# A change to a kernel

A Trainium2 kernel in raw Bass. Each change is traced through the code before it is run; then its result is given, and at the end why.

## The inputs

From the reference program:

~~~python
D_MODEL = 1024
BATCH = 1
SEQ = 256
DEPTH = 2
HEAD_DIM = 64
A_HEADS = D_MODEL // 256
B_HEADS = D_MODEL // 256
C_HEADS = D_MODEL // 128
A_WIDTH = A_HEADS * HEAD_DIM
B_WIDTH = B_HEADS * HEAD_DIM
C_WIDTH = C_HEADS * HEAD_DIM
D_MIX = A_WIDTH + B_WIDTH + C_WIDTH
CHUNK = 128
LN_EPS = 1e-5
RW_DECAY_LORA = 64
RW_A_LORA = 64
RW_GATE_LORA = 128
GN_EPS = 64e-5
C_KV_GROUPS = 2
C_Q_PER_GROUP = C_HEADS // C_KV_GROUPS
C_KV_WIDTH = C_KV_GROUPS * HEAD_DIM
CMP_BLOCK = 32
CMP_STRIDE = 16
CMP_HIDDEN = 2 * HEAD_DIM
SLC_BLOCK = 64
SLC_TOPK = 16
WINDOW = 512
Q_BLOCK = 128
NEG_INF = -1e30
FORCE = 1e4
ROPE_THETA = 500000.0
ROPE_DIM = HEAD_DIM // 4
D_FF = 2816
N_EXPERTS = 8
TOP_K = 2
PLE_DIM = 256
RMS_EPS = 1e-6
N_DENSE = (DEPTH + 1) // 2
N_MOE = DEPTH // 2
A_SIZES = (A_WIDTH, A_WIDTH)
B_SIZES = (B_WIDTH, B_WIDTH, B_WIDTH, RW_DECAY_LORA, RW_A_LORA, RW_GATE_LORA)
C_SIZES = (C_WIDTH,) + (C_KV_WIDTH,) * 6 + (3 * C_HEADS,)
A_COLS = 2 * A_WIDTH
NA_HEADS = 8
def setup_inputs(seed=0):
    out = dict(first_inputs(seed))
    for name, value in second_inputs(seed + 1).items():
        if name != "x":
            out[name + "_2"] = value
    return out
def setup_inputs(seed=0):
    import zlib
    import numpy as np
    out = dict(_drawn_inputs(seed))
    spreads = {}
    factors = {'b_gate_2': 8.0,
     'final_g_2': 7.627,
     'na_rpb_2': 12.928,
     'diff_lambda_2': 5.977,
     'diff_subln_g_2': 4.792,
     'gqa_sink_2': 8.0,
     'router_b': 3.525}
    for name, (base, spread) in spreads.items():
        noise = np.random.default_rng([zlib.crc32(name.encode()), seed]).standard_normal(out[name].shape)
        drawn = base * np.exp(spread * noise) if base else spread * noise
        out[name] = __import__('jax').numpy.asarray(drawn.astype(out[name].dtype))
    for name, factor in factors.items():
        out[name] = (out[name] * factor).astype(out[name].dtype)
    return out
~~~

## The kernel

This version passes the check below. Parts that the changes do not touch are left out, as marked.

~~~python
from contextlib import ExitStack
import math
import numpy as np
import concourse.bass as bass
from concourse import mybir
F32 = mybir.dt.float32
F32R = mybir.dt.float32r
I32 = mybir.dt.int32
ACT = mybir.ActivationFunctionType
ALU = mybir.AluOpType
AX = mybir.AxisListType
P = 128
DM = 1024
SEQ = 256
NBLK = SEQ // P
KT = DM // P
# ... lines 17 to 19 left out
CH = FT // 2
NE = 8
PLE = 256
NLAYER = 2
# ... lines 24 to 37 left out
SLAB = 2048
# ... lines 39 to 43 left out
    def __init__(self, nc, ctx, name, step=1):
        self.sem, self.base, self.step = ctx.enter_context(nc.semaphore(name)), 0, step
# ... lines 46 to 51 left out
        self.counter, self.base, self.names, self.at = counter, counter.base, list(names), 0
# ... lines 53 to 60 left out
    half, exact = 16, 8
# ... lines 62 to 124 left out
    def slab(self, n, inner):
        rows = SLAB // inner
        return self.ring[:, n % SLOTS, 0:rows * inner].rearrange("p (a b) -> p a b", b=inner)
    def loads_until(self, n):
        return sum(self.plan[m] is not None for m in range(n % SLOTS, n + 1, SLOTS))
    def arrived(self, n):
        return self.loaded[n % SLOTS].sem, 16 * self.loads_until(n)
    def load(self, sp, n, src=None):
        src = self.plan[n] if src is None else src
        sp.dma_start(self.ring[:, n % SLOTS, 0:src.shape[1]], src).then_inc(self.loaded[n % SLOTS].sem, 16)
    def stream(self, sp, name, used, stop=None):
        first, last = self.range[name]
        until = min(last + SLOTS, len(self.plan))
        if stop is not None:
            until = min(until, first + stop)
        if self.stop_at is not None:
            until = min(until, max(self.stop_at, last))
        while self.next < until:
            n = self.next
            if self.plan[n] is not None:
                if n - SLOTS >= first:
                    sp.wait_ge(*used(n - SLOTS - first))
                self.load(sp, n)
            self.next += 1
class Core:
    def __init__(self, nc, ctx, arg):
        self.nc, self.ctx, self.arg, self.count = nc, ctx, arg, 0
# ... lines 152 to 155 left out
        self.hnT = None
        self.cols1 = self.sb("cols1", [P, vec_width(VEC1)])
# ... lines 158 to 162 left out
        self.bank = [self.psum[:, 512 * i:512 * (i + 1)] for i in range(8)]
# ... lines 164 to 167 left out
        self.product, self.act_stored, self.dve_stored = sig("product"), sig("act_stored"), sig("dve_stored")
# ... lines 169 to 181 left out
        self.rope_step, self.bias_step = sig("rope_step"), sig("bias_step")
        self.scratch_io, self.moved = sig("scratch_io", 16), sig("moved", 16)
        self.ks_moved, self.kw_moved = sig("ks_moved", 16), sig("kw_moved", 16)
# ... lines 185 to 187 left out
    def tmp(self, ctx, name, shape, dt=F32):
        self.count += 1
        return ctx.enter_context(self.nc.sbuf_tensor(f"{name}_{self.count}", shape, dt))
    def new_hnT(self, ctx):
        self.hnT = self.tmp(ctx, "hnT", [P, KT, SEQ])
    def c(self, name):
        at, rows, width = CONST_AT[name]
        if at < KEPT_W:
            return self.const[0:rows, at:at + width]
        return self.const1[0:rows, at - KEPT_W:at - KEPT_W + width]
# ... lines 198 to 201 left out
    K.n_sums = n_parts
# ... lines 203 to 211 left out
VEC1 = [("g_mix", 8), ("g_ffn", 8), ("g_ple", 8), ("rw_mu", 8), ("rw_w0", 2), ("rw_a0", 2), ("rw_k_k", 2),
        ("rw_k_a", 2), ("rw_r_k", 2), ("nsa_cmp_pos", 16)]
VEC2 = [("norm_g_2", 24), ("b_gate_2", 24), ("diff_subln_g_2", 1)]
def vec_at(table, name, layer):
    at = 0
    for n, rows in table:
        if n == name:
            return NLAYER * at + layer * rows
        at += rows
    raise KeyError(name)
# ... lines 222 to 233 left out
    parts = {
        "ln": np.concatenate([over(get("gm_ln_g")), over(get("gm_ln_b"))], axis=1),
        "ws": get("gm_ws").transpose(2, 0, 1).reshape(P, RH * P),
        "lora_up": np.concatenate([get("rw_w_up"), get("rw_a_up")], axis=0),
        "g_up": get("rw_g_up"),
        "gn": np.concatenate(gn, axis=0),
# ... lines 240 to 244 left out
    return np.concatenate([parts[name] for name, _ in PARAMS], axis=1)
def row_to_all(t, offset, n, parts=P):
    return bass.AP(tensor=t.tensor, offset=offset, ap=[[0, parts], [1, n]])
def setup_stage(K, T):
    nc, arg, W = K.nc, K.arg, K.weights
# ... lines 250 to 258 left out
            sp.dma_start(K.cols1[:, :], arg["cols1"]).then_inc(K.inputs_in.sem, 16)
# ... lines 260 to 286 left out
    for dst, src in moves:
# ... lines 288 to 290 left out
    def __init__(self, K, ctx, gain_at, cols, banks, parts=None):
        self.K, self.banks, self.parts, self.n_sums = K, banks, parts, K.n_sums
# ... lines 293 to 296 left out
        at = SEQ if self.banks[kt] in self.banks[0:kt] else 0
        return self.K.bank[self.banks[kt]][:, at:at + SEQ]
    def sum(self, v):
        K = self.K
        K.nc.vector.tensor_reduce(self.stat[:, 0, :], K.sums[:, :, 0:self.n_sums], AX.X, ALU.add).then_inc(K.norm_summed.sem, 1)
    def root(self, a):
        K = self.K
# ... lines 304 to 307 left out
        K = self.K
# ... lines 309 to 311 left out
            K.nc.vector.tensor_scalar(self.diag[:, blk, :], K.c("ident"), self.stat[:, 2, blk:blk + 1], None,
                                      ALU.mult).then_inc(K.norm_diag.sem, 1)
    def turn(self, t, kt):
        K = self.K
        for k in range(kt):
            if self.banks[k] == self.banks[kt]:
                t.wait_ge(*K.norm_low(k + 1))
        for blk in range(NBLK):
            if kt == 0:
                t.wait_ge(*K.norm_diag(blk + 1))
            last = K.nc.tensor.matmul(self.out(kt)[:, blk * P:(blk + 1) * P], K.h[:, blk, kt * P:(kt + 1) * P],
                                      self.diag[:, blk, :], start=True, stop=True)
        last.then_inc(K.norm_turned.sem, 1)
    def high(self, a, kt):
        K = self.K
        a.wait_ge(*K.norm_turned(kt + 1))
        K.nc.scalar.activation(self.parts[0][:, kt, :], self.out(kt), ACT.Copy, scale=self.gain(kt)).then_inc(K.norm_high.sem, 1)
    def low(self, v, kt):
        K = self.K
        v.wait_ge(*K.norm_high(kt + 1))
        K.nc.vector.scalar_tensor_tensor(self.parts[1][:, kt, :], self.out(kt), self.gain(kt), as_f(self.parts[0][:, kt, :]),
                                         ALU.mult, ALU.subtract).then_inc(K.norm_low.sem, 1)
    def whole(self, a, kt):
        K = self.K
        a.wait_ge(*K.norm_turned(kt + 1))
        K.nc.scalar.activation(K.hnT[:, kt, :], self.out(kt), ACT.Copy, scale=self.gain(kt)).then_inc(K.norm_low.sem, 1)
    def ready(self, t, kt):
        t.wait_ge(*self.K.norm_low(kt + 1))
    def done(self):
        K = self.K
        for s, n in ((K.norm_summed, 1), (K.norm_root, 1), (K.norm_diag, NBLK), (K.norm_turned, KT), (K.norm_low, KT)):
            s.advance(n)
        if self.parts:
            K.norm_high.advance(KT)
def norm_rows_stage(K, rows, gain, at_sync):
    nc = K.nc
    ctx = ExitStack()
# ... lines 349 to 391 left out
def product3(nc, out, steps, ready=None):
    n = 3 * len(steps)
    j = 0
    for k, ((ah, al), (bh, bl)) in enumerate(steps):
        if ready:
            ready(k)
        for a, b in ((ah, bh), (ah, bl), (al, bh)):
            last = nc.tensor.matmul(out, a, b, start=(j == 0), stop=(j == n - 1))
            j += 1
    return last
class SplitSlabs:
    def __init__(self, K, ctx, name, used, slots=2, widths=None, tiles=None, places=None):
        self.K, self.used, self.widths, self.tiles = K, used, widths or {}, tiles or {}
        first, until = K.weights.range[name]
        self.places = [first + n for n in places or range(until - first)]
        self.count, self.slots = len(self.places), slots
        self.parts = [K.tmp(ctx, n, [P, slots, SLAB], F32R) for n in ("slab_high", "slab_low")]
# ... lines 409 to 417 left out
    def high(self, a, n):
        if n < self.count:
            a.wait_ge(*self.K.weights.arrived(self.places[n]))
            if n >= self.slots:
                a.wait_ge(*self.used(n - self.slots))
            for out, raw in zip(self.pieces(self.of(self.parts[0], n), n), self.pieces(self.raw(n), n)):
                self.K.nc.scalar.activation(out, raw, ACT.Copy).then_inc(self.K.split_hi.sem, 1)
    def low(self, v, n):
        if n < self.count:
            pieces = zip(*(self.pieces(t, n) for t in (self.of(self.parts[1], n), self.raw(n), self.of(self.parts[0], n))))
            for k, (out, raw, hi) in enumerate(pieces):
                v.wait_ge(self.K.split_hi.sem, self.hi + (n + KT // 2 if n else k + 1))
                self.K.nc.vector.tensor_tensor(out, raw, as_f(hi), ALU.subtract).then_inc(self.K.split_lo.sem, 1)
# ... lines 431 to 443 left out
    def split(self, n):
        return self.K.split_lo.sem, self.lo + n + KT // 2
    def ready(self, t, n):
        if n:
            t.wait_ge(*self.split(n))
            return None
        def wait(k):
            if k % 2 == 0:
                t.wait_ge(self.K.split_lo.sem, self.lo + k // 2 + 1)
        return wait
    def both(self, n):
        return [self.of(part, n) for part in self.parts]
    def done(self):
        self.K.split_hi.advance(self.count + KT // 2 - 1)
        self.K.split_lo.advance(self.count + KT // 2 - 1)
def dense_ffn_stage(K, name, weight, factor, gain_at, cols):
    nc, W = K.nc, K.weights
    first, last_slab = W.range[name]
# ... lines 462 to 466 left out
    ctx = ExitStack()
    with ctx:
        hn = hn_parts(K, ctx)
        norm = NormTurn(K, ctx, gain_at, cols, (0, 1, 2, 3, 6, 7, 0, 1), hn)
        gate, gate_sum, lift = (K.tmp(ctx, n, [P, 3, SEQ]) for n in ("gate_act", "gate_sum", "lift"))
# ... lines 472 to 474 left out
        high = K.tmp(ctx, "weight_high", [P, 2, 3, KT * P], F32R)
        low = K.tmp(ctx, "weight_low", [P, 2, 3, KT * P], F32R)
# ... lines 477 to 497 left out
        with nc.Block() as block:
# ... lines 499 to 532 left out
            def tile_down(t, i=None, opens=False, closes=False):
# ... lines 534 to 536 left out
                parts = list(enumerate(((hid_hi, hi), (hid_hi, lo), (hid_lo, hi))))
# ... lines 538 to 655 left out
        at, view = 0, {}
# ... lines 657 to 671 left out
        self.table = sb("bias_table", [32, 12])
        self.bias_rows = sb("bias_rows", [12, 512])
# ... lines 674 to 679 left out
        self.qT = sb("qT", [P, 8, SEQ])
        self.yT = sb("yT", [P, 8, SEQ])
        self.cmp_hidden = sb("cmp_hidden", [P, 2, 2 * NCMP])
        self.kcT = sb("kcT", [P, 2, SEQ])
        self.cmp_in = sb("cmp_in", [P, 2, 3, SEQ])
        self.vrows = sb("vrows", [P, 2, NBLK, P])
        self.gates = sb("gates", [P, NBLK, 24])
# ... lines 687 to 691 left out
def rope_programs(K, T, turns):
# ... lines 693 to 695 left out
    low = two_pi - hi - mid
# ... lines 697 to 706 left out
        for part in (hi, mid, low):
# ... lines 708 to 720 left out
def quad(par):
# ... lines 722 to 731 stand in the diff
    return n if n < HELD_AT else n + N_HELD
def project_stage(K, T, name, layer):
    nc, W = K.nc, K.weights
    first, _ = W.range[name]
    first_layer = layer == 0
# ... lines 737 to 744 stand in the diff
    def stored(n):
        return K.act_stored(by_act.index(n) + 1) if n in by_act else K.dve_stored(by_dve.index(n) + 1)
    def made(n):
        return K.product(job[n] + 1)
    bank_of = lambda n: K.bank[5 + job[n] % 3]
    ctx = ExitStack()
    with ctx:
        sb = lambda n, shape: K.tmp(ctx, n, shape)
        held = [K.ring_buf[:, (first + HELD_AT + n) % SLOTS, :] for n in range(N_HELD)]
        kcT = T.kcT
        hn = hn_parts(K, ctx)
        norm = NormTurn(K, ctx, vec_at(VEC1, "g_mix", layer), K.cols1, BLOCK1_NORM_BANKS, hn)
        S = SplitSlabs(K, ctx, name, used=lambda n: made(DENSE_JOBS[n]), widths={11: 24}, places=[place_of(n) for n in range(12)])
# ... lines 758 to 777 left out
        low_gate = AkT[:, :, :].rearrange("p c n -> p (c n)")
# ... lines 779 to 784 stand in the diff
        pos = vec_at(VEC1, "nsa_cmp_pos", layer)
        two = lambda bank, b=SEQ: bank[:, 0:2 * b].rearrange("p (a b) -> p a b", b=b)
# ... lines 787 to 791 left out
        ident = lambda par: K.c("ident")[quad(par), quad(par)]
# ... lines 793 to 795 left out
        bank = K.bank
# ... lines 797 to 805 left out
        dve = Steps(K.dve_step, ["low", "gate", "squares", "run", "run_prev", "clamped", "v", "inputs", ("mask", 0), "AkT",
                                 ("X", 1, 0), ("X", 1, 1), ("X", 2, 0), ("X", 2, 1), "gm_var", ("X", 3, 0), ("X", 3, 1), "RbT",
                                 "v_normed", ("X", 4, 0), ("X", 4, 1), "RkT", ("X", 5, 0), ("X", 5, 1), ("X", 6, 0), ("X", 6, 1)]
                    + [(n, c) for c in chunks for n in ("rhs", "S") if (n, c) != ("S", NRC - 1)] + ["gn_var"])
        pool = Steps(K.pool_step, [("mask", i) for i in levels] + ["shift_ready"])
        with nc.Block() as block:
            @block.sync
            def _(sp):
                def used(n):
                    return S.split(n if n < HELD_AT else n - N_HELD)
                W.stream(sp, name, used, stop=HELD_AT + 2 * N_HELD + 8)
                sp.wait_ge(*stored("kv"))
                for which in range(2):
                    for g in range(2):
                        src = kcT[g * HD:(g + 1) * HD, which, :]
# ... lines 821 to 828 stand in the diff
                    write_scratch(K, T, sp)
            @block.tensor
            def _(t):
                mm = nc.tensor.matmul
                def take_bank(n):
                    if job[n] >= 3:
                        t.wait_ge(*stored(jobs[job[n] - 3]))
                    return bank_of(n)
                def dense(n, half):
                    i = dense_at[n]
                    out, w = bank_of(n), S.both(i)
                    ready = None
# ... lines 841 to 862 stand in the diff
                    for c in chunks:
# ... lines 864 to 868 left out
                def products(n):
                    left, right, b = pairs_of[n]
# ... lines 871 to 887 left out
                def gate_rows():
                    t.wait_ge(*act("gate"))
# ... lines 890 to 895 left out
                def norms():
                    t.wait_ge(*dve("squares"))
                    mm(bank[4][:, :], K.c("per_head"), sq.rearrange("p a b -> p (a b)"), start=True, stop=True).then_inc(*pe.mark("norms"))
# ... lines 899 to 937 left out
                def mixed():
# ... lines 939 to 947 left out
                    last.then_inc(K.product.sem, 1)
                def rotate(n):
                    out, at = take_bank(n), rope_tile[n]
                    if at < 4:
# ... lines 952 to 960 stand in the diff
                        take_bank("compress")
                        t.wait_ge(*K.moved(8))
                    src = W.range[f"compress{layer}"][0] + N_HELD + which
                    if at == 0:
                        t.wait_ge(*W.arrived(src))
# ... lines 966 to 970 left out
                    if k == 7:
                        last.then_inc(K.product.sem, 1)
# ... lines 973 to 976 left out
                def chunk_rhs(c):
                    t.wait_ge(*dve(("S", c - 1)))
# ... lines 979 to 988 left out
                def chunk_out(c):
                    t.wait_ge(*act(("U", c)))
                    if c < NRC - 1:
# ... lines 992 to 996 left out
                        last.then_inc(*pe.mark(("S", c)))
# ... lines 998 to 1025 left out
                t.wait_ge(*dve("inputs"))
# ... lines 1027 to 1031 left out
                dense("q1", 0)
                level_left(1)
                t.wait_ge(*act("bonus"))
# ... lines 1035 to 1056 stand in the diff
                mixed()
                level_right(4)
                rotate("rope2")
                level_left(5)
                t.wait_ge(*dve("RkT"))
                for m in range(2 * NRC):
                    for par in PARITIES:
# ... lines 1064 to 1069 stand in the diff
                t.wait_ge(*dve(("X", NLEV, 0)))
                t.wait_ge(*dve(("X", NLEV, 1)))
# ... lines 1072 to 1086 left out
                chunk_solve(3)
                chunk_out(3)
                compress_part(7)
                if first_layer:
                    t.wait_ge(*stored("rope2"))
                    mm(bank_of("rope2")[0:12, :], T.table[:, :], K.c("bucket"), start=True, stop=True).then_inc(K.bias_step.sem, 1)
            @block.scalar
            def _(a):
                copy = lambda out, src: nc.scalar.activation(out, src, ACT.Copy)
                def store(n):
                    a.wait_ge(*made(n))
                    src = bank_of(n)
                    if n in zb_tile:
                        ins = copy(T.zb[:, zb_tile[n]:zb_tile[n] + 2, 1:SEQ + 1], two(src))
                    elif n in ("u", "v"):
# ... lines 1102 to 1112 stand in the diff
                        for which in range(2):
# ... lines 1114 to 1121 left out
                def copy_rows(n):
                    _, dst, b = rows_of[n]
                    a.wait_ge(*pe(n))
                    copy(dst, bank[b][:, :].rearrange("p (c n) -> p c n", n=P)).then_inc(*act.mark(n))
                def left_parts(i):
                    for h in halves:
                        a.wait_ge(*pe(("NX", i, h)))
                        copy(NX[:, 2 * h:2 * h + 2, :], bank[h][:, 0:SEQ].rearrange("p (c n) -> p c n", n=P)).then_inc(*act.mark(("NX", i, h)))
# ... lines 1130 to 1134 left out
                a.wait_ge(*dve("low"))
                nc.scalar.activation(low, z[0:HD, 6, :], ACT.Tanh).then_inc(*act.mark("tanh"))
                a.wait_ge(*dve("gate"))
                nc.scalar.activation(gate_in, z[:, 7, :], ACT.Sigmoid).then_inc(*act.mark("gate"))
# ... lines 1139 to 1149 left out
                copy(g_rows, two(bank[2])).then_inc(*act.mark("g"))
# ... lines 1151 to 1165 left out
                copy(NT, bank[0][:, :].rearrange("p (c n) -> p c n", n=P)).then_inc(*act.mark("NT"))
                a.wait_ge(*pe("bonus"))
                copy(bonus[:, :], bank[4][:, 0:2 * NRC]).then_inc(*act.mark("bonus"))
# ... lines 1169 to 1171 left out
                S.high(a, 10)
# ... lines 1173 to 1179 stand in the diff
                left_parts(4)
                store("gates")
                left_parts(5)
                a.wait_ge(*pe("Z"))
                a.wait_ge(*stored("rope2"))
                copy(Z[:, :, :], bank[4][:, :].rearrange("p (c n) -> p c n", n=P)).then_inc(*act.mark("Z"))
                for c in chunks:
                    a.wait_ge(*pe(("U", c)))
                    copy(U[:, c % 2, :, :], bank[1][:, 0:P].rearrange("p (t d) -> p t d", d=HD)).then_inc(*act.mark(("U", c)))
# ... lines 1189 to 1211 left out
            def _(v):
# ... lines 1213 to 1218 left out
                def shift_tokens(n):
                    at = zb_tile[n]
                    v.wait_ge(*stored(n))
# ... lines 1222 to 1233 left out
                def store(n):
                    v.wait_ge(*made(n))
# ... lines 1236 to 1244 stand in the diff
                        at = rope_tile[n]
                        over = lambda table: table[:, :].unsqueeze(1).broadcast_to([P, 2, SEQ])
                        old = T.qT[:, at:at + 2, :]
# ... lines 1248 to 1261 left out
                low_part.then_inc(*dve.mark("low"))
                gate_part.then_inc(*dve.mark("gate"))
# ... lines 1264 to 1282 left out
                nc.vector.tensor_scalar(sq, two(bank[4]), 1e-24, None, ALU.max).then_inc(*dve.mark("clamped"))
                S.low(v, 5)
                shift_tokens("z2")[1].then_inc(*dve.mark("v"))
# ... lines 1286 to 1302 left out
                mult(KdT, KdT, Wi).then_inc(*dve.mark("inputs"))
# ... lines 1304 to 1317 left out
                v.wait_ge(*stored("v"))
# ... lines 1319 to 1338 left out
                L(mult(cen[:, :, :], cen[:, :, :], every(0)))
# ... lines 1340 to 1352 stand in the diff
                for c in chunks:
# ... lines 1354 to 1368 left out
                    v.wait_ge(*pe(("S", c)))
# ... lines 1370 to 1376 left out
                    last.then_inc(*dve.mark(("S", c)))
# ... lines 1378 to 1389 left out
                L(mult(all_m(Y), all_m(Y), spread(stat[:, 0, :])))
                nc.vector.tensor_tensor(Y, Y, shift[:, :, :], ALU.add)
                if first_layer:
                    v.wait_ge(*K.bias_step(1))
                    nc.vector.tensor_tensor(T.bias_rows[:, :], bank_of("rope2")[0:12, :], K.c("rel_mask"), ALU.add).then_inc(K.bias_step.sem, 1)
    S.done()
    norm.done()
    K.product.advance(len(jobs))
    K.act_stored.advance(len(by_act))
    K.dve_stored.advance(len(by_dve))
    K.moved.advance(8)
# ... lines 1401 to 1403 left out
def first_steps(t, S, norm):
    for kt in range(4):
        norm.turn(t, kt)
    arrived = S.ready(t, 0)
# ... lines 1408 to 1413 left out
def add_product_stage(K, name, leftT, factor=1.0):
    nc, W = K.nc, K.weights
    first, _ = W.range[name]
    n_slabs = DM // 256
    with nc.Block() as block:
# ... lines 1419 to 1429 left out
        def _(pe):
            for n in range(n_slabs):
                pe.wait_ge(*W.arrived(first + n))
                w = W.slab(first + n, 256)
                for b in range(NBLK):
# ... lines 1435 to 1437 left out
                    last.then_inc(K.product.sem, 1)
# ... lines 1439 to 1454 left out
def nsa_stage(K, T, layer):
    nc, W = K.nc, K.weights
    name = f"w_out{layer}"
    first, _ = W.range[name]
    U, LEAD, NP, NPT = 6 * 4, 2, 3, 6
# ... lines 1460 to 1467 left out
    half = lambda t, j: t[j * HD:(j + 1) * HD]
    rows_of = lambda blk: slice(blk * P, (blk + 1) * P)
    Y = T.zb.rearrange("p a b -> p (a b)")[:, 1536:2048].rearrange("p (c n) -> p c n", n=P)
    ctx = ExitStack()
    with ctx:
# ... lines 1473 to 1509 left out
        with nc.Block() as block:
# ... lines 1511 to 1515 left out
            def _(t):
                mm = nc.tensor.matmul
# ... lines 1518 to 1525 left out
                def turn(u):
                    t.wait_ge(*nm_(u + 1))
                    if u:
                        t.wait_ge(*st(u))
                    else:
                        t.wait_ge(*act("vcmp"))
                    for j in range(2):
                        for kb in range(blocks_of(u)):
                            last = nc.tensor.transpose(turned_at(u, j, kb, turned_bank),
                                                       prob[:, u % NP, j, kb * P:min((kb + 1) * P, keys_of(u))], K.c("ident"))
                    last.then_inc(tu.sem, 1)
# ... lines 1537 to 1676 left out
        self.slab = [sig(f"expert_slab{s}", 16) for s in range(SLOTS)]
        self.placed, self.weighed, self.gathered = sig("placed"), sig("weighed"), sig("gathered")
        self.x_high, self.x_low = sig("x_high"), sig("x_low")
        self.high = [sig(f"expert_high{k}") for k in range(3)]
        self.low = [sig(f"expert_low{k}") for k in range(3)]
        self.used = [sig(f"expert_used{k}") for k in range(3)]
# ... lines 1683 to 1689 left out
    ctx = ExitStack()
    with ctx:
        rows = K.tmp(ctx, "hn_rows", [P, NBLK, DM])
# ... lines 1693 to 1699 left out
        table = K.tmp(ctx, "item_table", [1, 32], I32)
# ... lines 1701 to 1704 left out
    ctx = ExitStack()
# ... lines 1706 to 1708 left out
        lg, first, second, a = sb("logits", be), sb("first", be), sb("second", be), sb("route_tmp", be)
# ... lines 1710 to 1784 left out
def moe_experts(K, rows, slot_of, gate_of, table):
    nc, arg, W, M = K.nc, K.arg, K.weights, K.moe
    high, low, used = M.high, M.low, M.used
# ... lines 1788 to 1792 left out
    ctx = ExitStack()
    with ctx:
# ... lines 1795 to 1799 left out
        gate, hidden = sb("expert_gate", [P, 2, 256]), sb("expert_hidden", [P, 256])
# ... lines 1801 to 1807 left out
        with nc.Block() as block:
# ... lines 1809 to 1833 left out
            def _(t):
# ... lines 1835 to 1859 left out
                def turn(c, i):
                    t.wait_ge(M.hid.sem, i * CH + (c + 1))
                    for j in range(2):
                        last = nc.tensor.transpose(K.bank[4][:, j * P:(j + 1) * P], hidden[:, j * P:(j + 1) * P], K.c("ident"))
                    last.then_inc(M.turned.sem, 1)
# ... lines 1865 to 2027 left out
def ple_stage(K, T, layer, name):
    nc, W = K.nc, K.weights
    first, _ = W.range[name]
    n_slabs = DM // 256
    proj_bank = (4, 5, 0, 1)
    parts = [(0, (0, 1), 6), (1, (0, 1), 7), (2, (0, 1), 2), (3, (0,), 3), (3, (1,), 4)]
# ... lines 2034 to 2040 stand in the diff
                   + [("gate", i) for i in range(2, count)])
        act = Steps(K.act_step, [("gate", i) for i in every])
        dve = Steps(K.dve_step, [("mixed", i) for i in every])
        rows = lambda b: slice(b * SEQ, (b + 1) * SEQ)
        over = lambda blocks: slice(blocks[0] * SEQ, (blocks[-1] + 1) * SEQ)
# ... lines 2046 to 2052 stand in the diff
                    sp.dma_start(dst, src).then_inc(K.params_in.sem, 16)
            @block.tensor
            def _(t):
                def proj(n):
# ... lines 2057 to 2060 left out
                                                    w[:, kt, n * 256:(n + 1) * 256], start=(kt == 0), stop=(kt == 1))
# ... lines 2062 to 2077 stand in the diff
                proj(1)
                for kt in range(4):
                    norm.turn(t, kt)
# ... lines 2081 to 2086 left out
                t.wait_ge(*dve(("mixed", 0)))
                gates(4)
# ... lines 2089 to 2096 stand in the diff
                    nc.scalar.activation(gate[:, n, over(blocks)], K.bank[bank][:, over(blocks)], ACT.Sigmoid).then_inc(*act.mark(("gate", i)))
                def squares(i):
                    n, blocks, bank = parts[i]
                    a.wait_ge(*K.h_added(i + 1))
                    for b in blocks:
                        add_square(K, b, n, n_slabs, K.bank[bank][:, rows(b)])
# ... lines 2103 to 2108 stand in the diff
                load_sqrt(K)
                squares(count - 1)
            @block.vector
# ... lines 2112 to 2118 stand in the diff
                    nc.vector.tensor_tensor(mixed, mixed, K.bank[proj_bank[n]][:, over(blocks)], ALU.mult).then_inc(*dve.mark(("mixed", i)))
                    v.wait_ge(*dve(("mixed", i)))
# ... lines 2121 to 2126 stand in the diff
class Block2Tensors:
    def __init__(self, K, ctx):
# ... lines 2129 to 2136 left out
        parts = sb("branch_parts", [P, 2, 4, SEQ], F32R)
# ... lines 2138 to 2152 left out
N_PROJECT = 15
# ... lines 2154 to 2161 left out
PIECE_AT = [sum(PIECES_OF[:i]) for i in range(len(MIXER_JOBS) + 1)]
PIECE_OWNER = [i for i, n in enumerate(PIECES_OF) for _ in range(n)]
PIECE_SLOTS = 6
FIRST_STEP_JOB = 6
N_UNITS = 24
def mixer_stage(K, T, name, layer):
    nc, W = K.nc, K.weights
    first, _ = W.range[name]
# ... lines 2170 to 2176 left out
    NP, NPT, NS = 2, 2, 8
# ... lines 2178 to 2185 left out
    with ctx:
        sb = lambda n, shape, dt=F32: K.tmp(ctx, n, shape, dt)
        hn = hn_parts(K, ctx)
        norm = NormTurn(K, ctx, vec_at(VEC2, "norm_g_2", layer) + KT, K.cols2, NORM_BANKS, hn)
        high, low = (sb(n, [P, PIECE_SLOTS, SLAB // 2], F32R) for n in ("slab_high", "slab_low"))
        gate, half_bias = sb("branch_gate", [P, 3, 2, SEQ]), sb("half_bias", [P, 24])
# ... lines 2192 to 2204 left out
        by_act = [i for i, (kind, b, n) in enumerate(jobs) if kind == "gate" or (i < N_PROJECT and i % 2 == 0)]
        by_dve = [i for i in range(n_jobs) if i not in by_act]
        def stored(i):
            return K.act_stored(by_act.index(i) + 1) if i in by_act else K.dve_stored(by_dve.index(i) + 1)
# ... lines 2209 to 2246 left out
        with nc.Block() as block:
            @block.sync
            def _(sp):
# ... lines 2250 to 2252 left out
                used = lambda n: split_done(PIECE_AT[n + 1] - 1)
# ... lines 2254 to 2261 left out
            def _(t):
                mm = nc.tensor.matmul
                def ready(i, kt):
                    q = PIECE_AT[i] + kt // 4
                    if i == 0:
                        if kt % 2 == 0:
                            t.wait_ge(*K.split_lo(kt // 2 + 1))
                        norm.ready(t, kt)
                        if 1 <= kt <= 4:
                            norm.turn(t, kt + 3)
                    elif kt % 4 == 0:
                        t.wait_ge(*split_done(q))
                def dense(i, half):
# ... lines 2275 to 2315 left out
                def turn(u):
                    t.wait_ge(*nm_(u + 1))
                    if u:
                        t.wait_ge(*st(u))
                    for j in maps(u):
                        for kb in blocks:
                            last = nc.tensor.transpose(turned_bank[:, (2 * j + kb) * P:(2 * j + kb + 1) * P],
                                                       prob[:, u % NP, j, at(kb)], K.c("ident"))
                    last.then_inc(tu.sem, 1)
# ... lines 2325 to 2376 left out
                def split(i):
                    for q in pieces_by(i):
                        owner = PIECE_OWNER[q]
                        if q == PIECE_AT[owner]:
                            a.wait_ge(*W.arrived(first + owner))
                        if q >= PIECE_SLOTS:
                            a.wait_ge(*K.product(PIECE_OWNER[q - PIECE_SLOTS] + 1))
                        copy(high_piece(q), raw_piece(q)).then_inc(K.split_hi.sem, 1)
                def store(i):
                    if i not in by_act:
                        return
                    kind, b, c = jobs[i]
                    a.wait_ge(*K.product(i + 1))
                    if kind != "gate":
                        copy_out(i, copy).then_inc(K.act_stored.sem, 1)
                        return
                    m = 4 * b + c
                    if m >= 3:
                        a.wait_ge(*stored(JOB_AT["branch", (m - 3) // 4, (m - 3) % 4]))
                    for j in range(2):
                        col = b * KT + 2 * c + j
                        last = nc.scalar.activation(gate[:, m % 3, j, :], dense_bank(i)[:, j * SEQ:(j + 1) * SEQ], ACT.Tanh,
                                                    bias=half_bias[:, col:col + 1], scale=0.5)
                    last.then_inc(K.act_stored.sem, 1)
# ... lines 2401 to 2462 left out
            def _(v):
                L = lambda ins: link(v, K.dve_chain, ins)
                def split(i):
                    for q in pieces_by(i):
                        v.wait_ge(*K.split_hi(q + 3))
                        nc.vector.tensor_tensor(low_piece(q), raw_piece(q), as_f(high_piece(q)),
                                                ALU.subtract).then_inc(K.split_lo.sem, 1)
                def store(i):
                    if i not in by_dve:
                        return
                    kind, b, c = jobs[i]
                    v.wait_ge(*K.product(i + 1))
                    if kind != "branch":
                        copy_out(i, nc.vector.tensor_copy).then_inc(K.dve_stored.sem, 1)
                        return
                    m = 4 * b + c
                    v.wait_ge(*stored(JOB_AT["gate", b, c]))
                    out = T.mergedT[:, 2 * c:2 * c + 2, :]
                    dst = gate[:, m % 3, :, :] if b else out
                    ins = nc.vector.scalar_tensor_tensor(dst, gate[:, m % 3, :, :], 1.0, halves(dense_bank(i)), ALU.add, ALU.mult)
                    if b:
                        L(ins)
                        ins = nc.vector.tensor_tensor(out, out, dst, ALU.add)
                    ins.then_inc(K.dve_stored.sem, 1)
# ... lines 2487 to 2671 left out
def hn_parts(K, ctx):
    both = K.tmp(ctx, "hnT_parts", [P, KT, 2, SEQ], F32R)
    return both[:, :, 0, :], both[:, :, 1, :], both
def block1(K, tensors, arg):
# ... lines 2676 to 2678 left out
    for l in range(NLAYER):
# ... lines 2680 to 2682 left out
            nsa_stage(K, T, l)
# ... lines 2684 to 2694 stand in the diff
        dense_ffn_stage(K, f"ffn2{l}{j}", [by_slab(arg[n][l, j]) for n in ("ffn_w_gate_2", "ffn_w_up_2", "ffn_w_down_2")], 0.5,
                        vec_at(VEC2, "norm_g_2", l) + 2 * j * KT, K.cols2)
# ... lines 2697 to 2711 left out
def column_slabs(w):
    *lead, rows, cols = w.shape
    n = cols // 256
    t = w[..., 0:n * 256].reshape(-1, rows // P, P, n, 256).transpose(0, 3, 2, 1, 4)
    return np.ascontiguousarray(t).reshape(*lead, n, P, rows // P * 256)
# ... lines 2717 to 2724 left out
def kernel(**inputs):
# ... lines 2726 to 2728 left out
    arrays, arg = {}, {}
    for name in NAMES:
        arrays[f"in_{name}"] = np.ascontiguousarray(inputs[name])
# ... lines 2732 to 2737 stand in the diff
    both = np.stack([np.asarray(inputs[name])[0].reshape(NE, 2, KT // 2, P, CH, 256) for name in ("moe_w1", "moe_w3")], axis=5)
# ... lines 2739 to 2748 left out
    for name, a in arrays.items():
        arg[name[3:]] = nc.dram_tensor(name, a.shape, mybir.dt.from_np(a.dtype), kind="ExternalInput").ap()
    scratch = {"bias_scratch": (12, 512), "skew_scratch": (P, 12 * 512), "na_scratch": (NLAYER, 64, 3720)}
    for name, shape in scratch.items():
        arg[name] = nc.dram_tensor(name, shape, F32, kind="Internal").ap()
# ... lines 2754 to 2757 left out
~~~

## The check

Each version is built for the chip and then run in the instruction-level simulator with its race detector on. The run must end, and the outputs must be finite and agree with the reference within bounds. A version can fail by a data race, a semaphore race, a deadlock, NaN or inf, wrong values, a read of memory that it has not written, or a refusal by the build. The simulator fills memory that was never written with NaN and refuses most reads of bytes that still belong to an earlier tile. The race detector takes semaphore waits and drains, with what follows from them, as order. Queue order serves between TensorE's matmuls and transposes, except in the row-tile case below; on another engine it does not order a compute instruction's write after an earlier compute instruction's read, whatever the distance. It also counts as data races, when nothing orders them, two engines on one PSUM bank and 32-partition quadrant, reads included; two matmuls from different row tiles of one tiling mode into one bank and quadrant; and two Pool instructions in which different Q7 cores both read or both write the same 16 partitions, the cores being counted from each operand's start partition. A wait on an engine's compute instruction covers its earlier compute instructions. Most reads of SBUF or PSUM bytes last written under another tensor's name are refused, padding included.

## Change 1, to the kernel above

~~~diff
--- before.py
+++ after.py
@@ -722,10 +722,11 @@
     return slice(par * HD, (par + 1) * HD)
 PARITIES = range(2)
 NORM_BANKS = (4, 5, 6, 7, 2, 3, 4, 5)
-BLOCK1_JOBS = ["z3", "z1", "z0", "z2", "u", "v", "kv", "q0", "q1", "ks", "rope0", "kw", "rope1", "gates", "mix", "rope2", "rope3",
-               "compress"]
-DENSE_JOBS = ["z3", "z1", "z0", "z2", "u", "v", "kv", "q0", "q1", "ks", "kw", "gates"]
+BLOCK1_JOBS = ["z3", "z1", "z0", "z2", "u", "v", "kv", "q0", "q1", "keys", "rope0", "rows", "rope1", "gates", "mix", "rope2",
+               "gate_rows", "rope3", "compress"]
+DENSE_JOBS = ["z3", "z1", "z0", "z2", "u", "v", "kv", "q0", "q1", "keys", "rows", "gates"]
 DENSE_COLUMNS = [5, 3, 2, 4, 0, 1, 8, 6, 7, 9, 10, 11]
+KV_AT = 9 * 256
 HELD_AT = 6
 N_HELD = 3
 def place_of(n):
@@ -737,8 +738,8 @@
     jobs = BLOCK1_JOBS
     job = {n: i for i, n in enumerate(jobs)}
     dense_at = {n: i for i, n in enumerate(DENSE_JOBS)}
-    by_act = ["z3", "z1", "z0", "z2", "u", "v", "kv", "ks", "gates", "compress"]
-    by_dve = ["q0", "q1", "rope0", "kw", "rope1", "mix", "rope2", "rope3"]
+    by_act = ["z3", "z1", "z0", "z2", "u", "v", "kv", "keys", "gates", "compress"]
+    by_dve = ["q0", "q1", "rope0", "rows", "rope1", "mix", "rope2", "gate_rows", "rope3"]
     zb_tile = {"z0": 0, "z1": 2, "z2": 4, "z3": 6}
     q_tile = {"q0": 0, "q1": 2}
     rope_tile = {"rope0": 0, "rope1": 2, "rope2": 4, "rope3": 6}
@@ -779,6 +780,7 @@
         low, gate_in = low_gate[0:HD, 0:SEQ], low_gate[:, SEQ:2 * SEQ]
         run_prev, gn_sq = sig, NX
         turns = shift[:, 0:2, :].rearrange("p c n -> p (c n)")
+        gateT = T.kcT[0:24, 0, :]
         rotated = Z[:, :, :].rearrange("p (a b) n -> p a (b n)", a=2)
         rope_by_vector, rope_by_scalar = rope_programs(K, T, turns) if first_layer else (None, None)
         col = lambda n, j: K.cols1[:, vec_at(VEC1, n, layer) + j:vec_at(VEC1, n, layer) + j + 1]
@@ -821,8 +823,8 @@
                         sp.dma_start(T.cmp_in[0:HD, which, g, :], src).then_inc(K.moved.sem, 16)
                         sp.dma_start(T.cmp_in[HD:P, which, g, 0:SEQ - 1], src[:, 1:SEQ]).then_inc(K.moved.sem, 16)
                 W.stream(sp, name, used)
-                for n, tile, there in (("ks", 4, K.ks_moved), ("kw", 6, K.kw_moved)):
-                    sp.wait_ge(*stored(n))
+                sp.wait_ge(*stored("keys"))
+                for tile, there in ((4, K.ks_moved), (6, K.kw_moved)):
                     sp.dma_start(T.qT[0:HD, tile + 1, :], T.qT[HD:P, tile, :]).then_inc(there.sem, 16)
                     sp.dma_start(T.qT[HD:P, tile + 1, :], T.qT[0:HD, tile, :]).then_inc(there.sem, 16)
                 if first_layer:
@@ -841,22 +843,13 @@
                     if half == 0:
                         take_bank(n)
                         ready = S.ready(t, i) if i else first_steps(t, S, norm)
-                    if n in ("ks", "kw") and half == 0:
-                        parts = [(out[:, 0:SEQ], "w", slice(0, P))]
-                    elif n in ("ks", "kw"):
-                        parts = [(out[:, SEQ + b * P:SEQ + (b + 1) * P], b, slice(P, 2 * P)) for b in range(NBLK)]
-                    elif n == "v":
-                        parts = [(out[:, half * SEQ:(half + 1) * SEQ], half, slice(0, 256))]
-                    elif n == "gates":
-                        parts = [(out[:, half * 24:(half + 1) * 24], half, slice(0, 24))]
-                    else:
-                        parts = [(out[:, half * SEQ:(half + 1) * SEQ], "w", slice(half * P, (half + 1) * P))]
-                    for dst, left, cols in parts:
-                        tokens = slice(None) if left == "w" else slice(left * P, (left + 1) * P)
-                        steps = [([part[:, kt, cols] for part in w], [x[:, kt, tokens] for x in hn[0:2]]) for kt in range(KT)]
-                        last = product3(nc, dst, steps if left == "w" else [(x, y) for y, x in steps], ready)
-                        ready = None
-                    if half:
+                    by_row = n in ("v", "rows")
+                    cols = slice(0, 24) if n == "gates" else slice(0, 256) if by_row else slice(half * P, (half + 1) * P)
+                    tokens = slice(half * P, (half + 1) * P) if by_row else slice(None)
+                    dst = out[0:24, 0:SEQ] if n == "gates" else out[:, half * SEQ:(half + 1) * SEQ]
+                    steps = [([part[:, kt, cols] for part in w], [x[:, kt, tokens] for x in hn[0:2]]) for kt in range(KT)]
+                    last = product3(nc, dst, [(x, y) for y, x in steps] if by_row else steps, ready)
+                    if half or n == "gates":
                         last.then_inc(K.product.sem, 1)
                 def turn_rows(n):
                     src, _, b = rows_of[n]
@@ -952,9 +945,15 @@
                         t.wait_ge(*stored("q0" if at == 0 else "q1"))
                     else:
                         t.wait_ge(*(K.ks_moved if at == 4 else K.kw_moved)(2))
-                        t.wait_ge(*stored("ks" if at == 4 else "kw"))
+                        t.wait_ge(*stored("keys"))
                     mm(out[:, :], K.c("rotate"), T.qT[:, at:at + 2, :].rearrange("p a b -> p (a b)"),
                        start=True, stop=True).then_inc(K.product.sem, 1)
+                def turn_gates():
+                    out = take_bank("gate_rows")
+                    t.wait_ge(*stored("gates"))
+                    for b in range(NBLK):
+                        last = nc.tensor.transpose(out[:, b * 24:(b + 1) * 24], gateT[:, b * P:(b + 1) * P], K.c("ident")[0:24, 0:24])
+                    last.then_inc(K.product.sem, 1)
                 def compress_part(k):
                     which, at = divmod(k, 4)
                     if k == 0:
@@ -1035,22 +1034,21 @@
                 turn_rows("B")
                 dense("q1", 1)
                 level_right(1)
-                dense("ks", 0)
+                dense("keys", 0)
                 level_left(2)
                 t.wait_ge(*act("B"))
                 turn_rows("Kd")
-                dense("ks", 1)
+                dense("keys", 1)
                 level_right(2)
                 rotate("rope0")
-                dense("kw", 0)
+                dense("rows", 0)
                 level_left(3)
                 t.wait_ge(*act("Kd"))
                 products("RbT")
-                dense("kw", 1)
+                dense("rows", 1)
                 level_right(3)
                 rotate("rope1")
                 dense("gates", 0)
-                dense("gates", 1)
                 level_left(4)
                 t.wait_ge(*dve("RbT"))
                 products("RkT")
@@ -1064,6 +1062,7 @@
                         last = mm(bank[4][quad(par), m * HD:(m + 1) * HD], mat(AkT, m)[quad(par)], mat(V, m)[quad(par)],
                                   start=True, stop=True)
                 last.then_inc(*pe.mark("Z"))
+                turn_gates()
                 rotate("rope3")
                 level_right(5)
                 compress_part(0)
@@ -1102,11 +1101,10 @@
                         ins = nc.scalar.activation((T.uT if n == "u" else T.v)[:, :, :], two(src), ACT.Gelu_apprx_tanh)
                     elif n == "kv":
                         ins = copy(kcT[:, :, :], two(src))
-                    elif n == "ks":
-                        copy(T.qT[:, 4, :], src[:, 0:SEQ])
-                        ins = copy(T.vrows[:, 0, :, :], two(src[:, SEQ:2 * SEQ], P))
+                    elif n == "keys":
+                        ins = copy(T.qT[:, 4:8:2, :], two(src))
                     elif n == "gates":
-                        ins = nc.scalar.activation(T.gates[:, :, :], two(src, 24), ACT.Sigmoid)
+                        ins = nc.scalar.activation(gateT, src[0:24, 0:SEQ], ACT.Sigmoid)
                     else:
                         sums = src[:, 0:6 * NCMP].rearrange("p (w n) -> p w n", w=2)
                         link(a, K.act_chain, copy(by_pos[:, :], sums[:, :, 2 * NCMP]))
@@ -1173,7 +1171,7 @@
                 left_parts(2)
                 copy_rows("Kd")
                 S.high(a, 11)
-                store("ks")
+                store("keys")
                 a.wait_ge(*dve("gm_var"))
                 nc.scalar.activation(gm_stat[:, 2, :], gm_stat[:, 1, :], ACT.Sqrt).then_inc(*act.mark("gm_root"))
                 left_parts(3)
@@ -1236,9 +1234,10 @@
                     src = bank_of(n)
                     if n in q_tile:
                         ins = nc.vector.tensor_copy(T.qT[:, q_tile[n]:q_tile[n] + 2, :], two(src))
-                    elif n == "kw":
-                        nc.vector.tensor_copy(T.qT[:, 6, :], src[:, 0:SEQ])
-                        ins = nc.vector.tensor_copy(T.vrows[:, 1, :, :], two(src[:, SEQ:2 * SEQ], P))
+                    elif n == "rows":
+                        ins = nc.vector.tensor_copy(T.vrows.rearrange("p w b n -> p b w n"), src[:, :].rearrange("p (b w n) -> p b w n", b=NBLK, w=2))
+                    elif n == "gate_rows":
+                        ins = nc.vector.tensor_copy(T.gates[:, :, :], two(src, 24))
                     elif n == "mix":
                         ins = mult(T.yT[:, 0:2, :], T.uT[:, :, :], two(src))
                     else:
@@ -1340,13 +1339,14 @@
                 nc.vector.tensor_tensor(T.v[:, :, :], cen[:, :, :], every(1), ALU.add).then_inc(*dve.mark("v_normed"))
                 for h in halves:
                     inverse(3, h)
-                store("kw")
+                store("rows")
                 masked("RkT", RkT, "until").then_inc(*dve.mark("RkT"))
                 store("rope1")
                 for h in halves:
                     inverse(4, h)
                 store("mix")
                 store("rope2")
+                store("gate_rows")
                 for h in halves:
                     inverse(5, h)
                 v.wait_ge(*act("Z"))
@@ -2034,7 +2034,10 @@
     count, every = len(parts), range(len(parts))
     ctx = ExitStack()
     with ctx:
-        norm = NormTurn(K, ctx, vec_at(VEC1, "g_ple", layer), K.cols1, (0, 1, 2, 3, 0, 1, 2, 3))
+        hn = hn_parts(K, ctx)
+        norm = NormTurn(K, ctx, vec_at(VEC1, "g_ple", layer), K.cols1, (0, 1, 2, 3, 0, 1, 2, 3), hn)
+        S = SplitSlabs(K, ctx, name, used=lambda n: pe(("gate", n)))
+        S.count = n_slabs
         gate = K.tmp(ctx, "ple_gate", [P, DM // 256, NBLK * SEQ])
         following = T.loads(K.arg, layer + 1) if layer + 1 < NLAYER else []
         pe = Steps(K.pe_step, [("proj", 0), ("proj", 1), ("gate", 0), ("gate", 1), ("proj", 2), ("proj", 3)]
@@ -2046,7 +2049,7 @@
         with nc.Block() as block:
             @block.sync
             def _(sp):
-                W.stream(sp, name, lambda n: pe(("gate", n if n < n_slabs - 1 else count - 1)) if n < n_slabs else pe(("proj", n_slabs - 1)))
+                W.stream(sp, name, lambda n: S.split(n) if n < n_slabs else pe(("proj", n_slabs - 1)))
                 if following:
                     sp.wait_ge(*pe(("proj", n_slabs - 1)))
                 for dst, src in following:
@@ -2062,16 +2065,15 @@
                     last.then_inc(*pe.mark(("proj", n)))
                 def gates(i):
                     n, blocks, bank = parts[i]
-                    t.wait_ge(*W.arrived(first + n))
-                    w = W.slab(first + n, 256)
+                    arrived, w = S.ready(t, n), S.both(n)
+                    def ready(kt):
+                        arrived(kt)
+                        norm.ready(t, kt)
+                        if 1 <= kt <= 4:
+                            norm.turn(t, kt + 3)
                     for b in blocks:
-                        for kt in range(KT):
-                            if n == 0 and b == 0:
-                                norm.ready(t, kt)
-                            last = nc.tensor.matmul(K.bank[bank][:, rows(b)], K.hnT[:, kt, b * P:(b + 1) * P], w[:, kt, :],
-                                                    start=(kt == 0), stop=(kt == KT - 1))
-                            if n == 0 and b == 0 and kt + 4 < KT:
-                                norm.turn(t, kt + 4)
+                        steps = [([x[:, kt, b * P:(b + 1) * P] for x in hn[0:2]], [part[:, kt, :] for part in w]) for kt in range(KT)]
+                        last = product3(nc, K.bank[bank][:, rows(b)], steps, ready if n == 0 and b == 0 else None)
                     last.then_inc(*pe.mark(("gate", i)))
                 t.wait_ge(*W.arrived(first + n_slabs))
                 proj(0)
@@ -2089,8 +2091,10 @@
             @block.scalar
             def _(a):
                 norm.root(a)
+                S.high(a, 0)
                 for kt in range(KT):
-                    norm.whole(a, kt)
+                    norm.high(a, kt)
+                S.high(a, 1)
                 def sigmoid(i):
                     n, blocks, bank = parts[i]
                     a.wait_ge(*pe(("gate", i)))
@@ -2103,6 +2107,7 @@
                 for i in every:
                     if i == count - 1:
                         squares(i - 1)
+                    S.high(a, i + 2)
                     sigmoid(i)
                     if 0 < i < count - 1:
                         squares(i - 1)
@@ -2112,7 +2117,12 @@
             def _(v):
                 norm.sum(v)
                 norm.scales(v)
+                S.low(v, 0)
+                for kt in range(KT):
+                    norm.low(v, kt)
+                S.low(v, 1)
                 for i, (n, blocks, bank) in enumerate(parts):
+                    S.low(v, i + 2)
                     v.wait_ge(*act(("gate", i)))
                     v.wait_ge(*pe(("proj", n)))
                     mixed = gate[:, n, over(blocks)]
@@ -2121,6 +2131,7 @@
                     part = K.h[:, blocks[0]:blocks[-1] + 1, n * 256:(n + 1) * 256]
                     nc.vector.tensor_tensor(part, part, mixed.rearrange("p (b c) -> p b c", c=SEQ), ALU.add).then_inc(K.h_added.sem, 1)
     norm.done()
+    S.done()
     K.h_added.advance(count)
     K.params_in.advance(len(following))
 LAMBDA_INIT = [0.8 - 0.6 * math.exp(-0.3 * l) for l in range(NLAYER)]
@@ -2684,11 +2695,11 @@
         if l == 0:
             dense_ffn_stage(K, "dense", [by_slab(arg[n][0]) for n in ("ffn_w1", "ffn_w3", "ffn_w2")], 1.0,
                             vec_at(VEC1, "g_ffn", l), K.cols1)
-        with ExitStack() as ctx:
-            K.new_hnT(ctx)
-            if l == 1:
+        if l == 1:
+            with ExitStack() as ctx:
+                K.new_hnT(ctx)
                 moe_stage(K, T, l)
-            ple_stage(K, T, l, f"ple{l}")
+        ple_stage(K, T, l, f"ple{l}")
     row_norm_stage(K, arg["g_final"], True)
 def block2(K, arg):
     def ffn(l, j):
@@ -2732,6 +2743,9 @@
     for names, lay in ((COLUMN_SLABS, column_slabs), (ROW_SLABS, row_slabs), (WHOLE_SLABS, whole_slab)):
         for name in names:
             arrays[f"in_{name}"] = lay(np.asarray(inputs[name]))
+    w_in = np.array(inputs["w_in"])
+    w_in[:, :, KV_AT + P:KV_AT + 3 * P] = w_in[:, :, KV_AT + P:KV_AT + 3 * P].reshape(NLAYER, DM, 2, P)[:, :, ::-1].reshape(NLAYER, DM, 2 * P)
+    arrays["in_w_in"] = column_slabs(w_in)
     rest = np.asarray(inputs["w_in"])[:, :, D_IN // 256 * 256:]
     arrays["in_w_in_rest"] = whole_slab(rest)
     arrays["in_moe_w2"] = arrays["in_moe_w2"].reshape(NE * CH, P, SLAB)
~~~

### Trace

**Step 1. Inventory.**
- Job lists: `ks`/`kw` become `keys`/`rows`, and `gate_rows` is inserted before `rope3`. There are 19 jobs, and `KV_AT` = 2304.
- `by_act`/`by_dve` are renamed, and `gate_rows` joins `by_dve`. This touches `product`, `act_stored`, `dve_stored` and banks 5 to 7.
- `gateT = T.kcT[0:24, 0, :]` is a new view of `kcT`.
- Sync: one wait on `stored("keys")` now precedes both pairs of moves.
- `dense`: `gates` gives [24, 256] in one half; `rows` is token-major; `keys` is feature-major.
- PE: `rotate` waits on `keys`, and `turn_gates` transposes two [24, 128] blocks into the bank of `gate_rows`.
- PE order: `dense("gates", 1)` is removed and `turn_gates()` is added after `Z`.
- ACT: `keys` goes to qT tiles 4 and 6; the `gates` sigmoid goes to `gateT`.
- DVE: `rows` goes to `vrows`, `gate_rows` to `T.gates`, with one store after `rope2`.
- `ple_stage`: `hn_parts`, `SplitSlabs`, high/low norm, `product3` and stream release by `S.split`.
- `block1`: `new_hnT` is made only for MoE.
- Host: the 128-column groups at 2432 and 2560 are swapped.

**Step 2. Host swap.** Slab 9 held columns 2304 to 2559 (ks, vs) and slab 10 held 2560 to 2815 (kw, vw). `KV_AT + P : KV_AT + 3 * P` is 2432 to 2688, that is vs and kw. After `[:, :, ::-1]`, slab 9 is ks, kw and slab 10 is vs, vw. The reversed view has to be copied by the second reshape, so the assignment does not read its own output. This matches `keys` and `rows`. The rest slab starts at 2816 and is untouched.

**Step 3. Product counts.** PE order is keys(9), rope0(10), rows(11), rope1(12), gates(13), mixed(14), rope2(15), gate_rows(16), rope3(17), compress(18). Each increments `product` once; `gates` does so through `if half or n == "gates"`. The numbers agree with `job`. ACT stores run keys, gates, compress, and DVE's new store follows `rope2`, as `by_dve` has it.

**Step 4. Can `turn_gates` deadlock?** It waits on `stored("gates")`. ACT reaches that store after `left_parts(4)`, whose products PE has issued by then. DVE's `store("gate_rows")` waits for product 17. PE gets there after `dve("RkT")`, which DVE marks earlier. `level_right(5)` comes after, and `inverse(5, h)` comes after the store. No cycle is visible.

**Step 5. Shapes.** `rows` source is (b, w, n), each half being token block b with 256 columns vs|vw, and the destination is rearranged to p b w n. They agree. The transpose input is [24, 128] with a 24x24 identity and its output [128, 24], at columns 0 and 24. `two(src, 24)` reads columns 0 to 47. That is consistent.

**Step 6. Banks.** `bank_of` is 5 + job % 3. Before: rope2 15 gives bank 5, rope3 16 gives 6, compress 17 gives 7. After: rope2 15 gives 5, gate_rows 16 gives 6, rope3 17 gives 7, compress 18 gives 5. Every job's take from the fourth job on is guarded by `stored(jobs[job[n] - 3])`: compress waits for rope2, gate_rows for gates, rope3 for mix. Is anything outside `take_bank` using these banks? Yes, the bias product of layer 0: `mm(bank_of("rope2")[0:12, :], T.table[:, :], K.c("bucket"), start=True, stop=True)`, written right after `compress_part(7)`.

**Step 7. Bias product against compress.** Its only added wait is `stored("rope2")`. PE already needed that value in `take_bank("compress")`, so it holds nothing. `compress_part(7)` increments `product` to 19. ACT's `store("compress")` waits for `made("compress")`, takes `src = bank_of(n)`, now bank 5, and reads `sums = src[:, 0:6 * NCMP]` over several instructions. PE goes straight on to write bank 5, partitions 0 to 11, all 512 columns (`bias_rows` is [12, 512]). Does any line hold PE until `stored("compress")`? None is printed between these neighbours. TensorE's write and ScalarE's reads therefore meet on bank 5, quadrant 0, unordered. The Trainium skill's PSUM page names any two engines on one bank and quadrant as a collision and asks for semaphore guards by bank. Before the change the two used banks 7 and 5, so the wait on `rope2` was enough. The overwrite could also spoil the sums in partitions 0 to 11.

**Step 8. `gateT` over `kcT`.** Sync issues DMAs from `kcT[g * HD:(g + 1) * HD, which, :]` after `stored("kv")`, incrementing `moved` eight times. Two of them (g = 0, which = 0) read rows 0 to 23. ACT's `gates` sigmoid now writes those rows. Who waits for `moved`? PE does, in `compress_part(0)`, issued after `turn_gates`. ACT's `store` prints only `made(n)`. `ks_moved` cannot stand in, since it counts other DMAs, and the skill's DMA page says two DMAs through the same engine are not ordered and completion needs its own full count. PE before `gates` waits on `rope1`'s inputs, none of which depend on `moved`. A write after an unfinished DMA read is a second unordered pair, unless a left-out ACT line waits on `moved`.

**Step 9. PLE split.** Set `S.count` = 4. `split_hi` and `split_lo` take 4 + 3 = 7 increments, and `done` advances count + 3 = 7. `S.high(a, 2)` waits on `("gate", 0)`, and `S.high(a, 3)`, at i = 1, on `("gate", 1)`; neither needs a later ACT step. At i = 2 to 4, `n < self.count` skips. `norm.turn(t, kt + 3)` for kt = 1 to 4 covers columns 4 to 7, with `norm_low` of kt - 1 behind each. Raw slots are released after the low split, which followed the high one. New tiles are 16 KiB of parts plus 32 KiB of slabs, with 8 KiB of `hnT` gone; the total cannot be formed from the printed lines. No fault is seen.

**Step 10. Weighing.** The build should go through, and no cycle appears. The `kcT` overwrite is met first if no hidden wait covers it. The bank-5 meeting of the layer 0 bias product and the compress store rests on printed lines alone and stands on every schedule. Wrong values could follow from the latter, but the detector would be expected to report the unordered accesses first. The forecast is a data race.

Verdict before the run: it fails with a data race (chance of passing: 4 in 100).

### Result

The version failed with a data race.

~~~text
RaceCondition: Single-core race (core 0)
WRITE(kcT_8) without proper synchronization with prior op READ(kcT_8) that updates moved to 16, but this WRITE only waited on moved >= 0. The prior op is SDMA packets on HWDGE queue of SP (qSPDynamicHW) engines 0,1,2,3,4,5,6,7,8,9,10,11,12,13,14,15 (#23 on engine 0).
Prior Instruction I-113 :  SP DMACopy wait:S[act_stored]>=7 out=[dt.float32@cmp_in_9_set:[[1536, 64], [1, 256]]] in=[dt.float32@kcT_8_set:[[512, 64], [1, 256]]] queue=qSPDynamicHW mode=Copy oob_is_err=True cce_op=AluOpType.bypass single_packet=False ant_dge_precooked=False  update:S[moved]+=16
Current Instruction I-1493 : ACT Activation wait:S[product]>=14 out=[dt.float32@kcT_8_set:[[512, 24], [1, 256]]] in=[dt.float32@psum_set+3072:[[4096, 24], [1, 256]], 0, 1, 0] func=ActivationFunctionType.Sigmoid  update:S[act_stored]++1
~~~

## Trying a fix

Step 8 found it: I-113, the SP copy out of `kcT_8` that takes `moved` to 16, is still unordered when I-1493, the `gates` sigmoid with only `product` >= 14, writes 24 of its rows. ACT must wait for `moved(8)`. Step 7's bank-5 meeting is mended too.

~~~diff
--- before.py
+++ after.py
@@ -1088,5 +1088,5 @@
                 compress_part(7)
                 if first_layer:
-                    t.wait_ge(*stored("rope2"))
+                    t.wait_ge(*stored("compress"))
                     mm(bank_of("rope2")[0:12, :], T.table[:, :], K.c("bucket"), start=True, stop=True).then_inc(K.bias_step.sem, 1)
             @block.scalar
@@ -1105,4 +1105,5 @@
                         ins = copy(T.qT[:, 4:8:2, :], two(src))
                     elif n == "gates":
+                        a.wait_ge(*K.moved(8))
                         ins = nc.scalar.activation(gateT, src[0:24, 0:SEQ], ACT.Sigmoid)
                     else:
~~~

The full count of eight moves closes the write over `kcT`; the moves depend on `kv` and likely only on splits that precede `gates`, so no cycle is seen. The bias product now follows ACT's last read of bank 5; DVE meets `bias_step` only at its end. The left-out ACT lines around the compress store could still hide a cycle, and the split in `ple_stage` has not yet been reached by a run. Neither looks likely. Chance of passing: 84 in 100.

The patched version passed the check.

The pass confirms that the two waits order the kernel for the detector; the patched version was not run on a chip. The first wait cures the reported race. The second orders the bias product after ACT's last bank-5 read and gives up their overlap; no run tested it alone. A free bank for the bias product would be another place to mend. That the moves depend only on earlier splits, and that no left-out ACT line closes a cycle, were guesses; the run ended, so neither closes a cycle.

## Why change 1 failed

The rule that decides the case is that a write over a buffer which a DMA reads must be ordered after those reads. Here nothing orders it: the message shows that the write waited for no count of `moved`. The full completion count gives that order. The Trainium skill's DMA page explains why the count must be full: each participating engine finishes on its own and adds its own part. Before the change the sigmoid went to `T.gates`, so `kcT` was not overwritten here.

A chip could be harmed: a late copy would put gate values into `cmp_in` in place of keys. How often is not run.

The second fault, not reported by any run, falls under the PSUM rule: two engines on one bank and quadrant need a semaphore between them. Banks 5 and 7 kept the bias product and the compress store apart before the new job moved compress to bank 5.

The trace in hindsight. The forecast was right. Step 8 decided it, and left open a hidden ACT line; the message settles that none covered the write. Its reason against `ks_moved` is false, though. Within one ring a later packet's write comes after an earlier packet's read, so the full count of a later copy on the same queue that uses the same engines would show that the reads of `kcT` are done. What holds is that the sigmoid waits only for product 14, while the printed wait on `ks_moved` stands in `rotate("rope2")`, which PE issues later. Step 10 put that pair first, conditionally, and the run agrees.

Recounted: gates is job 13 and so product 14, compress is job 18 in bank 5, and four pairs of copies make eight. The counts in Steps 3, 6 and 8 hold.

Step 7's meeting of the bias product and the compress store is likely a real second race, not run on its own. Step 9's space total was left open; the failing version already built and ran as far as the race, and the patched version passed through the PLE split as well.

To carry over. When a temporary is placed over a buffer that a DMA still reads, check that the write is ordered after those reads, by a wait for the full count of the copies or for something that follows their reads. A wait that another engine meets only after the write, as PE does in `compress_part(0)`, does not cover it. When a job is inserted into a list that picks banks by index modulo 3, recheck every use of a bank outside the job's own take.
